# A change to a kernel

A Trainium2 kernel in raw Bass. Each change is traced through the code before it is run; then its result is given, and at the end why.

## The inputs

From the reference program:

~~~python
D_MODEL = 1024
BATCH = 1
SEQ = 256
DEPTH = 2
N_A_LAYERS = DEPTH // 2
N_B_LAYERS = DEPTH - N_A_LAYERS
N_DENSE_LAYERS = (DEPTH + 1) // 2
N_MOE_LAYERS = DEPTH // 2
MLA_HEADS = 8
MLA_NOPE = 64
MLA_ROPE = 32
MLA_V = 64
MLA_QK = MLA_NOPE + MLA_ROPE
MLA_Q_LORA = 384
MLA_KV_LORA = 256
ROPE_BASE = 10000.0
SB_HEADS = 16
SB_KV_HEADS = 4
SB_GROUP = SB_HEADS // SB_KV_HEADS
SB_HEAD_DIM = 64
D_FF = 2816
N_EXPERTS = 8
TOP_K = 2
D_FF_EXPERT = 2816
PLE_DIM = 256
Q_BLOCK = 128
EPS = 1e-6
kernel_name = "yoco_mla_stickbreaking_moe_ple"
~~~

The reference program's inputs, by name, type and shape:

~~~text
x: float32 [1, 256, 1024]
p: float32 [2, 1, 256, 256]
positions: int32 [1, 256]
norm_attn_a: float32 [1, 1024]
w_a_in: float32 [1, 1024, 672]
norm_q_lat: float32 [1, 384]
norm_kv_lat: float32 [1, 256]
w_q_up: float32 [1, 384, 768]
w_kv_up: float32 [1, 256, 1024]
qk_norm_q: float32 [1, 96]
qk_norm_k: float32 [1, 96]
w_a_out: float32 [1, 512, 1024]
norm_kv_shared: float32 [1024]
w_kv_shared: float32 [1024, 512]
norm_attn_b: float32 [1, 1024]
w_q_b: float32 [1, 1024, 1024]
w_o_b: float32 [1, 1024, 1024]
norm_ffn: float32 [2, 1024]
w_ffn_gu: float32 [1, 1024, 5632]
w_ffn_down: float32 [1, 2816, 1024]
w_router: float32 [1, 1024, 8]
w_exp_gu: float32 [1, 8, 1024, 5632]
w_exp_down: float32 [1, 8, 2816, 1024]
norm_ple: float32 [2, 1024]
w_ple_gate: float32 [2, 1024, 1024]
w_ple_up: float32 [2, 256, 1024]
~~~

## The kernel

This version passes the check below. Parts that the changes do not touch are left out, as marked.

~~~python
from contextlib import ExitStack
import math
import numpy as np
import concourse.bass as bass
from concourse import mybir
F32 = mybir.dt.float32
F32R = mybir.dt.float32r
I32 = mybir.dt.int32
ALU = mybir.AluOpType
ACT = mybir.ActivationFunctionType
AX = mybir.AxisListType
P = 128
D = 1024
T = 256
NT = T // P
KD = D // P
EPS = 1e-6
HA, NOPE, ROPE, VD = 8, 64, 32, 64
HALF = ROPE // 2
QK = NOPE + ROPE
QL, KVL = 384, 256
NLAT = (QL + KVL) // P
ROPE_BASE = 10000.0
HB, G, HD = 16, 4, 64
FF = 2816
GW = 256
NG = FF // GW
# ... lines 28 to 32 left out
NSPLIT = 3
NEG = -1.0e30
G_ATTN_A, G_FFN, G_PLE, G_KVS, G_ATTN_B, G_LAT = 0, 8, 24, 40, 48, 56
NGAIN = G_LAT + NLAT
def ring_plan():
    order = [("a_in", u) for u in range(3)] + [("q_up", 0), ("q_up", 1), ("kv_up", 0)]
    order += [("a_out", u) for u in range(2)]
    def swiglu(gu, down):
        units = []
        for g in range(NG):
            units += [(gu, 2 * g), (gu, 2 * g + 1)]
            if g:
# ... lines 45 to 51 stand in the diff
    expert = swiglu("gu", "down")
# ... lines 53 to 55 left out
def build(nc, a, out):
    order, expert_units, tail, FRONT = ring_plan()
    UNITS = len(expert_units)
    place = {k: i for i, k in enumerate(order)}
# ... lines 60 to 62 left out
    def sb(name, shape, dt=F32, stack=None):
        return (stack or es).enter_context(nc.sbuf_tensor(name, shape, dt))
    def sem(name):
        return es.enter_context(nc.semaphore(name))
    ps = es.enter_context(nc.psum_tensor("ps", [P, 8, 512], F32))
    ring = sb("ring", [P, NSLOT, SLOT])
    h = sb("h", [P, NT, D])
    hs = sb("hs", [P, NT, D])
    hnT = sb("hnT", [P, KD, T])
    junk = sb("junk", [P, D])
    ident = sb("ident", [P, P])
    lower = sb("lower", [P, P])
    before = sb("before", [P, P])
# ... lines 76 to 79 left out
    gains_raw = sb("gains_raw", [NGAIN, P])
    gainT = sb("gainT", [P, NGAIN])
    pT = sb("pT", [P, 2, 2, T])
# ... lines 83 to 89 stand in the diff
    maskA = sb("maskA", [P, 3 * P], F32, ph)
    gq = sb("gq", [P, 2, QK], F32, ph)
    pos_i = sb("pos_i", [P, NT], I32, ph)
# ... lines 93 to 98 left out
    lat_sq = sb("lat_sq", [P, 2, NT], F32, ph)
    lat_rstd = sb("lat_rstd", [P, 2, NT], F32, ph)
# ... lines 101 to 105 left out
    qk_sq = sb("qk_sq", [P, 2, NT, HA], F32, ph)
    qk_rstd = sb("qk_rstd", [P, 2, NT, HA], F32, ph)
# ... lines 108 to 116 left out
    oTA = sb("oTA", [P, 4, T], F32, ph)
    ph.close()
    ph = ExitStack()
# ... lines 120 to 126 left out
    d_high = sb("d_high", [P, 2, T], F32R, dense_parts)
    d_low = sb("d_low", [P, 2, T], F32R, dense_parts)
# ... lines 129 to 153 left out
    last = ExitStack()
# ... lines 155 to 159 left out
    ph = ExitStack()
    sig0 = sb("sig0", [P, NT, D], F32, ph)
    ph.close()
    sig = (sig0, sig1)
    ph = ExitStack()
    hnT2 = sb("hnT2", [P, KD, T], F32, ph)
    negT = sb("negT", [P, P], F32, ph)
# ... lines 167 to 181 stand in the diff
    a_ready, lat_sq_done, lat_scaled, lat_T, latT_done = map(
        sem, ("a_ready", "lat_sq_done", "lat_scaled", "lat_T", "latT_done"))
    q_done, kv_done, kpe_spread, qkv_copied, qk_ready = map(
        sem, ("q_done", "kv_done", "kpe_spread", "qkv_copied", "qk_ready"))
    qk_T, qT_done, kT_done = map(sem, ("qk_T", "qT_done", "kT_done"))
    sc_ready, sc_read, exp_done, probs_ready, probs_T, probsT_done, oA_ready, oTA_done, a_out_ready, o_b_ready = map(
# ... lines 188 to 197 stand in the diff
        sem, ("lg_ready", "top_done", "gexp_done", "picked_done", "pos_ready", "route_done"))
    e_pick, e_pick_g, e_pickT, e_pickT_done, e_xg, e_xg_full, e_xg_high, e_xg_low, e_gu_half, e_gu, e_silu_done, e_act_done = map(
        sem, ("e_pick", "e_pick_g", "e_pickT", "e_pickT_done", "e_xg", "e_xg_full", "e_xg_high", "e_xg_low", "e_gu_half", "e_gu", "e_silu_done", "e_act_done"))
    e_T, e_high_done, e_low_done, e_down, e_y_low, e_y_high, e_scat, e_added = map(
        sem, ("e_T", "e_high_done", "e_low_done", "e_down", "e_y_low", "e_y_high", "e_scat", "e_added"))
# ... lines 203 to 205 left out
    def view(pos, k, n):
        return slot_of_unit(pos)[:, 0:k * n].rearrange("p (k n) -> p k n", k=k)
# ... lines 208 to 212 left out
    DENSE = place[("ffn_gu", 0)]
# ... lines 214 to 219 left out
    def arrivals(units, slot, first=0):
        return sum(16 * (2 if name in TWO_LOADS else 1) for i, (name, _) in enumerate(units) if (first + i) % NSLOT == slot)
    def landed_wait(eng, pos, n=None, units=expert_units):
# ... lines 223 to 228 left out
    def unit_dma(sp_, name, u, pos, e=None):
# ... lines 230 to 243 left out
        elif name == "down":
            w = a["w_exp_down"][0, bass.ds(e, 1)].rearrange("e k n -> (e k) n")
            dst, src = view(pos, 2, D), rows(w, 2 * u, 2 * u + 2)
        else:
            w, per, n, kk = src3[name]
            k0, k1 = per * u, min(per * (u + 1), kk)
            dst, src = view(pos, k1 - k0, n), rows(w, k0, k1)
            if name in TWO_LOADS:
                for k in range(2):
                    sp_.dma_start(dst[:, k:k + 1], src[:, k:k + 1]).then_inc(landed[pos % NSLOT], 16)
                return
# ... lines 255 to 272 stand in the diff
    @block.sync
# ... lines 274 to 281 stand in the diff
            unit_dma(sp_, *order[pos], pos)
        def next_loads(n, units, e=None):
            for i, (name, u) in enumerate(units):
                sp_.wait_ge(low_done, n * UNITS + (UNITS + i - NSLOT + 1))
# ... lines 286 to 310 left out
        def link(ins):
            chain[0] += 1
            ins.then_inc(pool_chain, 1)
            pool.wait_ge(pool_chain, chain[0])
# ... lines 315 to 318 left out
        link(pool.affine_select(out=lower[:], in_=ones[:], compare_op=ALU.is_ge, fill=0.0, base=0,
                                pattern=[[-1, P]], channel_multiplier=1))
# ... lines 321 to 338 left out
    def _(act):
        chain = [0]
        def link(ins):
            chain[0] += 1
            ins.then_inc(act_chain, 1)
            act.wait_ge(act_chain, chain[0])
        def load_ln_exp():
            act.preload_act_table_set("natural_log_exp_and_others")
        def rsqrt_seed(r, dst):
# ... lines 348 to 390 stand in the diff
               .then_inc(qkv_copied, 1)
        act.wait_ge(kv_done, 1)
        for t in range(NT):
# ... lines 394 to 400 stand in the diff
        def highs(dst, i):
            for c in range(4):
                act.wait_ge(hn_ready, 4 * i + c + 1)
                t, half = c // 2, c % 2
                act.copy(dst[:, 4 * half:4 * half + 4, t * P:(t + 1) * P], hnT[:, 4 * half:4 * half + 4, t * P:(t + 1) * P]).then_inc(hn_high_done, 1)
        scale = 1.0 / math.sqrt(QK)
# ... lines 407 to 446 left out
        for g in range(NG):
# ... lines 448 to 456 left out
            for f in range(2):
                act.wait_ge(d_act_done, 2 * g + f + 1)
                if g:
                    act.wait_ge(d_down, g)
                act.copy(d_high[:, f, :], d_h[:, f, :]).then_inc(d_high_done, 1)
            high(3 * g + 4 if g < NG - 1 else UNITS - 1)
# ... lines 463 to 495 stand in the diff
            act.activation(gexp[:, t, :], lg[:, t, :], ACT.Exp, bias=ntop[:, t:t + 1]).then_inc(gexp_done, 1)
        def xg_high_part(k):
            act.wait_ge(e_xg_full, k + 1)
            act.copy(xg_high[:], junk[:].rearrange("p (k n) -> p k n", k=KD)).then_inc(e_xg_high, 1)
# ... lines 500 to 541 left out
                act.reg_add(passes, passes, 1)
# ... lines 543 to 555 stand in the diff
        def link(ins):
            chain[0] += 1
            ins.then_inc(dve_chain, 1)
            dve.wait_ge(dve_chain, chain[0])
# ... lines 560 to 578 left out
                link(dve.tensor_scalar(r, r, math.pi / 2, None, ALU.add))
# ... lines 580 to 587 stand in the diff
                n = src.shape[1]
                ins = dve.tensor_scalar(mean_sq[:, r, c:c + n], src, 1.0 / width, EPS, ALU.mult, ALU.add)
                c += n
            ins.then_inc(mean_ready, 1)
        def refine(r, y):
            m, w = mean_sq[:, r, 0:y.shape[1]], newton[:, 0:y.shape[1]]
            dve.wait_ge(seed_ready, r + 1)
            link(dve.tensor_tensor(w, y, y, ALU.mult))
# ... lines 596 to 622 stand in the diff
            dve.tensor_copy(kpe[:, t, :], ps[:, 2 * t + 1, KVL:KVL + ROPE]).then_inc(lat_scaled, 1)
        dve.wait_ge(lat_scaled, NT)
        dve.tensor_copy(qk[:, 1, :, :, NOPE:], bc(kpe[:, :, :].unsqueeze(2), [P, NT, HA, ROPE])).then_inc(kpe_spread, 1)
# ... lines 626 to 632 left out
        for w in range(2):
            dve.wait_ge(qkv_copied, 2 * w + 2)
            for t in range(NT):
# ... lines 636 to 643 stand in the diff
            x = qk[:, w].rearrange("p t h c -> p (t h) c")
            link(dve.tensor_tensor(x, x, bc(qk_rstd[:, w].rearrange("p t h -> p (t h)").unsqueeze(2), [P, NT * HA, QK]), ALU.mult))
# ... lines 646 to 677 left out
        for j in range(5):
            if j < 4:
# ... lines 680 to 689 stand in the diff
            dve.tensor_tensor(w_low[:, i % NSPLIT, :], slot_of_unit(pos), w_high[:, i % NSPLIT, :].bitcast(F32), ALU.subtract)\
               .then_inc(low_done, 1)
        def lows(high_part, dst, i):
            for c in range(4):
                dve.wait_ge(hn_high_done, 4 * i + c + 1)
# ... lines 695 to 702 stand in the diff
        for g in range(NG):
            if g < NG - 1:
                low(3 * g + 2)
            for f in range(2):
# ... lines 707 to 709 left out
                dve.tensor_tensor(d_h[:, f, :], d_silu[:, f, :], ps[:, 5 + 2 * f, 0:T], ALU.mult).then_inc(d_act_done, 1)
            if g < NG - 1:
                low(3 * g + 3)
            for f in range(2):
# ... lines 714 to 731 stand in the diff
            ins = dve.tensor_copy(kTB[HD:2 * HD, g, :], src)
        ins.then_inc(kTB_done, 1)
# ... lines 734 to 768 stand in the diff
# ... lines 769 to 786 left out
        link(dve.scalar_tensor_tensor(out=slot_of[:, :, 0:E], in0=ps[:, 1, 0:NT * E].rearrange("p (t e) -> p t e", t=NT), scalar=1.0,
                                      in1=picked[:], op0=ALU.add, op1=ALU.mult))
# ... lines 789 to 845 left out
        with dve.Fori(0, E) as e:
            many = dve.value_load(counts[0:1, bass.ds(e, 1)], min_val=0, max_val=T)
            with dve.If(many > CAP):
# ... lines 849 to 852 left out
# ... lines 853 to 890 stand in the diff
            nk = min(3, KD - 3 * u)
            w = view(pos, nk, QL + KVL + ROPE)
            for kk in range(nk):
                k = 3 * u + kk
                for t in range(NT):
                    lhsT = hnT[:, k, t * P:(t + 1) * P]
# ... lines 897 to 904 stand in the diff
# ... lines 905 to 944 left out
        for j in range(4):
# ... lines 946 to 958 left out
            for hh in range(2):
# ... lines 960 to 963 left out
# ... lines 964 to 984 stand in the diff
            pe.matmul(out, high_l, low_r, start=False, stop=False)
            return pe.matmul(out, low_l, high_r, start=False, stop=last)
        def parts(i, k, n):
            return [w[:, i % NSPLIT, 0:k * n].rearrange("p (k n) -> p k n", k=k) for w in (w_high, w_low)]
        def d_gate_up(i, u, g):
            pe.wait_ge(low_done, i + 1)
            wh, wl = parts(i, 4, 2 * GW)
            for f in range(2):
                if u == 0 and g:
                    pe.wait_ge(d_act_done, 2 * (g - 1) + f + 1)
                for s in range(2):
                    cols = slice(s * GW + f * P, s * GW + (f + 1) * P)
# ... lines 997 to 1000 left out
                if u == 0 and f == 1:
                    ins.then_inc(d_gu_half, 1)
                if u == 1:
                    ins.then_inc(d_gu if f else d_gu_first, 1)
# ... lines 1005 to 1069 stand in the diff
                for par in range(2):
                    r = slice(par * HD, (par + 1) * HD)
                    pe.matmul(ps[:, par, t * 256:(t + 1) * 256], kTB[r, g, t * P:(t + 1) * P], qTB[r, 2 * g:2 * g + 2, t * P:(t + 1) * P],
                              start=True, stop=True)
            for par in range(2):
                r = slice(par * HD, (par + 1) * HD)
                ins = pe.matmul(ps[:, 2 + par, 0:256], kTB[r, g, 0:P], qTB[r, 2 * g:2 * g + 2, P:T], start=True, stop=True)
# ... lines 1077 to 1083 stand in the diff
                pe.matmul(ps[:, 6, par * 256:(par + 1) * 256], lower[:], s[:, 1024 + par * 256:1024 + (par + 1) * 256], start=True, stop=False)
                ins = pe.matmul(ps[:, 6, par * 256:(par + 1) * 256], ones[:], s[:, par * 512 + 256:(par + 1) * 512], start=False, stop=True)
            ins.then_inc(sum_ready, 1)
        def heads(g):
# ... lines 1088 to 1094 stand in the diff
                pe.matmul(ps[r, 7, 0:256], vt[0], s[:, par * 512:par * 512 + 256], start=True, stop=True)
                pe.matmul(ps[r, 7, 256:512], vt[1], s[:, par * 512 + 256:(par + 1) * 512], start=True, stop=False)
                ins = pe.matmul(ps[r, 7, 256:512], vt[0], s[:, 1024 + par * 256:1024 + (par + 1) * 256], start=False, stop=True)
# ... lines 1098 to 1114 stand in the diff
        for t in range(NT):
# ... lines 1116 to 1195 left out
        with pe.Fori(0, E) as e:
            many = pe.value_load(counts[0:1, bass.ds(e, 1)], min_val=0, max_val=T)
            with pe.If(many > CAP):
                n = pe.snap(passes)
                gather(n + 1)
# ... lines 1201 to 1224 stand in the diff
        "w_router", "w_exp_gu", "w_exp_down", "norm_ple", "w_ple_gate", "w_ple_up"]
# ... lines 1226 to 1239 left out
~~~

## The check

Each version is built for the chip and then run in the instruction-level simulator with its race detector on. The run must end, and the outputs must be finite and agree with the reference within bounds. A version can fail by a data race, a semaphore race, a deadlock, NaN or inf, wrong values, a read of memory that it has not written, or a refusal by the build. The simulator fills memory that was never written with NaN and refuses most reads of bytes that still belong to an earlier tile.

## Change 1, to the kernel above

~~~diff
--- before.py
+++ after.py
@@ -45,7 +45,7 @@
                 units.append((down, g - 1))
         return units + [(down, NG - 1)]
     order += swiglu("ffn_gu", "ffn_down")
-    order += [("ple_gate0", u) for u in range(4)] + [("ple_up0", 0)]
+    order += [("ple_up0", 0)] + [("ple_gate0", u) for u in range(4)]
     order += [("kv_shared", u) for u in range(2)] + [("q_b", u) for u in range(4)]
     order += [("o_b", u) for u in range(4)]
     front = len(order)
@@ -83,7 +83,7 @@
     wr = sb("wr", [P, KD, E])
     sumsq = sb("sumsq", [P, 6, NT])
     rstd = sb("rstd", [P, 6, NT])
-    mean_sq = sb("mean_sq", [P, 8, 2 * NT * HA])
+    mean_sq = sb("mean_sq", [P, 6 * NT + 2, 2 * NT * HA])
     newton = sb("newton", [P, 2 * NT * HA])
     ph = ExitStack()
     p_in = sb("p_in", [P, 2, NT, 256], F32, ph)
@@ -167,15 +167,15 @@
     qTB = sb("qTB", [P, KD, T], F32, ph)
     kTB = sb("kTB", [P, G, T], F32, ph)
     vB = sb("vB", [P, NT, G * HD], F32, ph)
-    zm = sb("zm", [P, 2, 1536], F32, ph)
-    sp = sb("sp", [P, 2, 1536], F32, ph)
+    zm = sb("zm", [P, 3, 1536], F32, ph)
+    sp = sb("sp", [P, 3, 1536], F32, ph)
     oTB = sb("oTB", [P, KD, T], F32, ph)
     ph.close()
     x_in, gains_in, qkg_in, pos_in, p_inS, wr_in = map(sem, ("x_in", "gains_in", "qkg_in", "pos_in", "p_arrived", "wr_in"))
     landed = [sem(f"landed{i}") for i in range(NSLOT)]
     pool_chain, dve_chain, act_chain = map(sem, ("pool_chain", "dve_chain", "act_chain"))
     ident_ready, consts_ready, masks_b_ready = map(sem, ("ident_ready", "consts_ready", "masks_b_ready"))
-    small_T, pT_done = map(sem, ("small_T", "pT_done"))
+    gains_T, gains_read, p_T, pT_done = map(sem, ("gains_T", "gains_read", "p_T", "pT_done"))
     sq_done, mean_ready, seed_ready, hs_done, hT_done, hnT_done, h_updated = map(
         sem, ("sq_done", "mean_ready", "seed_ready", "hs_done", "hT_done", "hnT_done", "h_updated"))
     angles_done, trig_done = map(sem, ("angles_done", "trig_done"))
@@ -188,10 +188,10 @@
         sem, ("sc_ready", "sc_read", "exp_done", "probs_ready", "probs_T", "probsT_done", "oA_ready", "oTA_done", "a_out_ready", "o_b_ready"))
     high_done, low_done = map(sem, ("high_done", "low_done"))
     hn_ready, hn_high_done, hn_low_done = map(sem, ("hn_ready", "hn_high_done", "hn_low_done"))
-    d_gu_half, d_gu_first, d_gu, d_silu_done, d_act_done, d_high_done, d_low_done, d_down = map(
-        sem, ("d_gu_half", "d_gu_first", "d_gu", "d_silu_done", "d_act_done", "d_high_done", "d_low_done", "d_down"))
-    gate_ready, up_ready, sig_done = map(sem, ("gate_ready", "up_ready", "sig_done"))
-    kv_ready, qB_ready, kTB_done, vB_done, qTB_done = map(sem, ("kv_ready", "qB_ready", "kTB_done", "vB_done", "qTB_done"))
+    d_gu_half, d_gu_first, d_gu, d_silu_done, d_act_done, d_high_done, d_low_done, d_down, d_sum_ready = map(
+        sem, ("d_gu_half", "d_gu_first", "d_gu", "d_silu_done", "d_act_done", "d_high_done", "d_low_done", "d_down", "d_sum_ready"))
+    gate_ready, gate1_used, up_ready, sig_done = map(sem, ("gate_ready", "gate1_used", "up_ready", "sig_done"))
+    k_ready, v_ready, qB_ready, kTB_done, vB_done, qTB_done = map(sem, ("k_ready", "v_ready", "qB_ready", "kTB_done", "vB_done", "qTB_done"))
     z_ready, zm_done, ln_done, sp_done, sum_ready, w_done, att_done, oB_ready, oTB_done = map(
         sem, ("z_ready", "zm_done", "ln_done", "sp_done", "sum_ready", "w_done", "att_done", "oB_ready", "oTB_done"))
     lg_ready, top_done, gexp_done, picked_done, pos_ready, route_done = map(
@@ -255,18 +255,22 @@
         sp_.dma_start(dst, src).then_inc(landed[pos % NSLOT], 16)
     def released(name, u):
         return {
-            "a_in": (a_ready, u + 1), "q_up": (q_done, 1), "kv_up": (kv_done, 1), "a_out": (a_out_ready, u + 1),
-            "ffn_gu": (d_gu if u % 2 else d_gu_half, u // 2 + 1), "ffn_down": (d_down, u + 1), "ple_gate0": (gate_ready, u + 1),
-            "ple_up0": (up_ready, 1), "kv_shared": (kv_ready, 2), "q_b": (qB_ready, 4), "o_b": (o_b_ready, u + 1),
+            "a_in": (a_ready, u + 1), "q_up": (q_done, 1), "kv_up": (kv_done, 1), "a_out": (a_out_ready, NT),
+            "ffn_gu": (d_gu if u % 2 else d_gu_half, u // 2 + 1), "ffn_down": (d_down, u + 1), "ple_gate0": (gate_ready, NT),
+            "ple_up0": (up_ready, NT), "kv_shared": (v_ready, NT), "q_b": (qB_ready, 4), "o_b": (o_b_ready, NT),
             "gu": (e_gu if u % 2 else e_gu_half, u // 2 + 1), "down": (e_down, u + 1),
-            "ple_up1": (up_ready, 2), "ple_gate1": (gate_ready, 5 + u),
+            "ple_up1": (up_ready, 2 * NT), "ple_gate1": (gate1_used, u + 1),
         }[name]
     def bc(ap, shape):
         return ap.to_broadcast(shape)
     def banks(b0, b1):
         return ps[:, b0:b1, :].rearrange("p b n -> p (b n)")
     block = es.enter_context(nc.Block())
-    RS_NORM, RS_LAT, RS_QK = (0, 3, 4, 5, 6, 7), 1, 2
+    R_LAT, R_QK = NT, NT + 1
+    def norm_bank(k, t):
+        return 2 if k == 3 and t else 4 + 2 * t
+    def r_norm(k, t):
+        return NT * k + t + (2 if k else 0)
     G_PICK = 5
     def epos(name, u):
         return FRONT + eplace[(name, u)]
@@ -274,8 +278,20 @@
     def _(sp_):
         for t in range(NT):
             sp_.dma_start(h[:, t, :], a["x"][0, t * P:(t + 1) * P, :]).then_inc(x_in, 16)
+        for i, (w, n, r0) in enumerate((
+            ("norm_attn_a", 8, G_ATTN_A), ("norm_ffn", 16, G_FFN), ("norm_ple", 16, G_PLE), ("norm_attn_b", 8, G_ATTN_B),
+            ("norm_q_lat", 3, G_LAT), ("norm_kv_lat", 2, G_LAT + 3),
+        )):
+            sp_.dma_start(gains_raw[r0:r0 + n, :], a[w].rearrange("l (k d) -> (l k) d", d=P)).then_inc(gains_in, 16)
+        sp_.dma_start(gains_raw[G_KVS:G_KVS + 8, :], a["norm_kv_shared"].rearrange("(k d) -> k d", d=P)).then_inc(gains_in, 16)
+        sp_.dma_start(pos_i[:, :], a["positions"].rearrange("b (t p) -> p (b t)", p=P), allow_slow_non_contiguous=True).then_inc(pos_in, 16)
         for u in range(6):
             unit_dma(sp_, *order[u], u)
+        sp_.dma_start(gq[:, 0, :], a["qk_norm_q"].to_broadcast([P, QK])).then_inc(qkg_in, 16)
+        sp_.dma_start(gq[:, 1, :], a["qk_norm_k"].to_broadcast([P, QK])).then_inc(qkg_in, 16)
+        for i in range(2):
+            sp_.dma_start(p_in[:, i], a["p"][i, 0].rearrange("(t p) c -> p t c", p=P)).then_inc(p_inS, 16)
+        sp_.dma_start(wr[:, :, :], a["w_router"][0].rearrange("(k p) e -> p k e", p=P)).then_inc(wr_in, 16)
         for pos in range(6, FRONT):
             if pos >= NSLOT:
                 sp_.wait_ge(*raw_free(pos - NSLOT))
@@ -348,43 +364,33 @@
             act.wait_ge(mean_ready, r + 1)
             link(act.activation(dst, mean_sq[:, r, 0:dst.shape[1]], ACT.Ln))
             act.activation(dst, dst, ACT.Exp, scale=-0.5).then_inc(seed_ready, 1)
+        def norm_tile(k, t):
+            if k == 0:
+                act.wait_ge(x_in, 16 * (t + 1))
+            elif k < 5:
+                act.wait_ge(h_updated, 2 * (k - 1) + t + 1)
+            if NT * k + t:
+                act.wait_ge(sq_done, NT * k + t)
+            act.activation(junk[:], h[:, t, :], ACT.Square, accum_out=sumsq[:, k, t:t + 1]).then_inc(sq_done, 1)
+            rsqrt_seed(r_norm(k, t), rstd[:, k, t:t + 1])
         def norm(k):
             for t in range(NT):
-                if k == 0:
-                    act.wait_ge(x_in, 16 * NT)
-                elif k <= 4:
-                    act.wait_ge(h_updated, 2 * (k - 1) + t + 1) if k != 4 else act.wait_ge(h_updated, 6 + t + 1)
-                if NT * k + t:
-                    act.wait_ge(sq_done, NT * k + t)
-                act.activation(junk[:], h[:, t, :], ACT.Square, accum_out=sumsq[:, k, t:t + 1]).then_inc(sq_done, 1)
-            rsqrt_seed(RS_NORM[k], rstd[:, k, :])
-        for i, (w, n, r0) in enumerate((
-            ("norm_attn_a", 8, G_ATTN_A), ("norm_ffn", 16, G_FFN), ("norm_ple", 16, G_PLE), ("norm_attn_b", 8, G_ATTN_B),
-            ("norm_q_lat", 3, G_LAT), ("norm_kv_lat", 2, G_LAT + 3),
-        )):
-            act.dma_start(gains_raw[r0:r0 + n, :], a[w].rearrange("l (k d) -> (l k) d", d=P)).then_inc(gains_in, 16)
-        act.dma_start(gains_raw[G_KVS:G_KVS + 8, :], a["norm_kv_shared"].rearrange("(k d) -> k d", d=P)).then_inc(gains_in, 16)
-        act.dma_start(pos_i[:, :], a["positions"].rearrange("b (t p) -> p (b t)", p=P), allow_slow_non_contiguous=True).then_inc(pos_in, 16)
-        act.dma_start(gq[:, 0, :], a["qk_norm_q"].to_broadcast([P, QK])).then_inc(qkg_in, 16)
-        act.dma_start(gq[:, 1, :], a["qk_norm_k"].to_broadcast([P, QK])).then_inc(qkg_in, 16)
-        for i in range(2):
-            act.dma_start(p_in[:, i], a["p"][i, 0].rearrange("(t p) c -> p t c", p=P)).then_inc(p_inS, 16)
-        act.dma_start(wr[:, :, :], a["w_router"][0].rearrange("(k p) e -> p k e", p=P)).then_inc(wr_in, 16)
+                norm_tile(k, t)
         load_ln_exp()
         norm(0)
         act.wait_ge(angles_done, 1)
         act.activation(sincos[:].rearrange("p s t i -> p (s t i)"), red[:].rearrange("p s t i -> p (s t i)"), ACT.Sin).then_inc(trig_done, 1)
         load_ln_exp()
-        for i in range(2):
-            act.wait_ge(small_T, 2 + i)
-            act.copy(pT[:, i].rearrange("p c t -> p (c t)"), ps[:, 1 + i, :]).then_inc(pT_done, 1)
         act.wait_ge(a_ready, 3)
         for t in range(NT):
             if t:
                 act.wait_ge(lat_sq_done, 2)
             act.activation(junk[:, 0:QL], ps[:, 2 * t, 0:QL], ACT.Square, accum_out=lat_sq[:, 0, t:t + 1]).then_inc(lat_sq_done, 1)
             act.activation(junk[:, QL:QL + KVL], ps[:, 2 * t + 1, 0:KVL], ACT.Square, accum_out=lat_sq[:, 1, t:t + 1]).then_inc(lat_sq_done, 1)
-        rsqrt_seed(RS_LAT, lat_rstd[:].rearrange("p a t -> p (a t)"))
+        rsqrt_seed(R_LAT, lat_rstd[:].rearrange("p a t -> p (a t)"))
+        for i in range(2):
+            act.wait_ge(p_T, i + 1)
+            act.copy(pT[:, i].rearrange("p c t -> p (c t)"), ps[:, 6 + i, :]).then_inc(pT_done, 1)
         act.wait_ge(q_done, 1)
         for t in range(NT):
             act.copy(qk[:, 0, t].rearrange("p (b h) c -> p b (h c)", b=2), ps[:, 2 * t:2 * t + 2, 0:4 * QK])\
@@ -394,7 +400,7 @@
             kv = banks(4 + 2 * t, 6 + 2 * t).rearrange("p (h c) -> p h c", c=NOPE + VD)
             act.copy(qk[:, 1, t, :, 0:NOPE], kv[:, :, 0:NOPE])
             act.copy(va[:, t], kv[:, :, NOPE:]).then_inc(qkv_copied, 1)
-        rsqrt_seed(RS_QK, qk_rstd[:].rearrange("p a t h -> p (a t h)"))
+        rsqrt_seed(R_QK, qk_rstd[:].rearrange("p a t h -> p (a t h)"))
         act.wait_ge(qk_T, 4)
         for j in range(4):
             act.copy(qkT[:, 0, 2 * j:2 * j + 2, :].rearrange("p h t -> p (h t)"), ps[0:QK, j, :]).then_inc(qT_done, 1)
@@ -463,33 +469,35 @@
         load_ln_exp()
         norm(2)
         act.preload_act_table(ACT.Sigmoid)
-        def sigmoids(i):
-            act.wait_ge(gate_ready, 4 * i + 4)
-            for t in range(NT):
-                act.activation(sig[i][:, t, :], banks(4 * i + 2 * t, 4 * i + 2 * t + 2), ACT.Sigmoid).then_inc(sig_done, 1)
-        sigmoids(0)
-        load_ln_exp()
-        norm(3)
-        act.wait_ge(kv_ready, 2)
+        def sigmoid(i, t):
+            act.wait_ge(gate_ready, 2 * i + t + 1)
+            act.activation(sig[i][:, t, :], banks(4 + 2 * t, 6 + 2 * t), ACT.Sigmoid).then_inc(sig_done, 1)
+        for t in range(NT):
+            sigmoid(0, t)
+            load_ln_exp()
+            norm_tile(3, t)
+            if t == 0:
+                act.preload_act_table(ACT.Sigmoid)
+        act.wait_ge(v_ready, NT)
         act.copy(vB[:].rearrange("p t d -> p (t d)"), ps[:, 1, :]).then_inc(vB_done, 1)
         for b in range(4):
             act.wait_ge(qB_ready, b + 1)
             act.mul(qTB[:, 2 * b:2 * b + 2, :].rearrange("p c t -> p (c t)"), ps[:, 4 + b, :], HD ** -0.5).then_inc(qTB_done, 1)
         def soft(g):
             act.wait_ge(zm_done, g + 1)
-            if g >= 2:
-                act.wait_ge(oB_ready, g - 1)
-            link(act.activation(sp[:, g % 2], zm[:, g % 2], ACT.Abs))
-            link(act.activation(sp[:, g % 2], sp[:, g % 2], ACT.Exp, scale=-1.0))
-            act.activation(sp[:, g % 2], sp[:, g % 2], ACT.Ln, bias=1.0).then_inc(ln_done, 1)
+            if g >= 3:
+                act.wait_ge(oB_ready, g - 2)
+            link(act.activation(sp[:, g % 3], zm[:, g % 3], ACT.Abs))
+            link(act.activation(sp[:, g % 3], sp[:, g % 3], ACT.Exp, scale=-1.0))
+            act.activation(sp[:, g % 3], sp[:, g % 3], ACT.Ln, bias=1.0).then_inc(ln_done, 1)
         def weights_of(g):
             act.wait_ge(w_done, g + 1)
-            act.activation(sp[:, g % 2], zm[:, g % 2], ACT.Exp).then_inc(att_done, 1)
-        for g in range(G + 1):
-            if g < G:
-                soft(g)
-            if g:
-                weights_of(g - 1)
+            act.activation(sp[:, g % 3], zm[:, g % 3], ACT.Exp).then_inc(att_done, 1)
+        for step in range(G + 2):
+            if step >= 2:
+                weights_of(step - 2)
+            if step < G:
+                soft(step)
         norm(4)
         act.wait_ge(top_done, 1)
         for t in range(NT):
@@ -543,13 +551,15 @@
         n = act.snap(passes)
         high(2, n, tail)
         load_ln_exp()
-        act.wait_ge(e_added, n * 2)
-        norm(5)
+        for t in range(NT):
+            act.wait_ge(e_added, n * 2 - (1 - t))
+            norm_tile(5, t)
         act.preload_act_table(ACT.Sigmoid)
         high(3, n, tail)
         highs(hn_high, 1)
         high(4, n, tail)
-        sigmoids(1)
+        for t in range(NT):
+            sigmoid(1, t)
     @block.vector
     def _(dve):
         chain = [0]
@@ -580,8 +590,9 @@
         rf = red[:].rearrange("p s t i -> p (s t i)")
         PIF = 3.1415925
         dve.tensor_scalar(rf, rf, PIF, -PIF, ALU.min, ALU.max).then_inc(angles_done, 1)
-        dve.wait_ge(small_T, 1)
-        link(dve.tensor_copy(gainT[:], ps[:, 0, 0:NGAIN]))
+        dve.wait_ge(gains_T, 1)
+        dve.tensor_copy(gainT[:], ps[:, 0, 0:NGAIN]).then_inc(gains_read, 1)
+        dve.wait_ge(gains_read, 1)
         def means(r, parts):
             c = 0
             for src, width in parts:
@@ -596,27 +607,38 @@
             link(dve.tensor_tensor(w, w, m, ALU.mult))
             link(dve.tensor_scalar(w, w, -0.5, 1.5, ALU.mult, ALU.add))
             link(dve.tensor_tensor(y, y, w, ALU.mult))
-        def norm(k, gain, dst=hnT, gain2=None, signal=hnT_done):
-            dve.wait_ge(sq_done, NT * (k + 1))
-            means(RS_NORM[k], ((sumsq[:, k, :], D),))
-            refine(RS_NORM[k], rstd[:, k, :])
-            for t in range(NT):
+        def norm(k, gain, update, dst=hnT, gain2=None, signal=hnT_done):
+            def root(t):
+                refine(r_norm(k, t), rstd[:, k, t:t + 1])
                 dve.tensor_scalar(hs[:, t, :], h[:, t, :], rstd[:, k, t:t + 1], None, ALU.mult).then_inc(hs_done, 1)
-            for t in range(NT):
+            def mean(t):
+                dve.wait_ge(sq_done, NT * k + t + 1)
+                means(r_norm(k, t), ((sumsq[:, k, t:t + 1], D),))
+            def turned(t):
                 for half in range(2):
                     f = 2 * t + half
                     dve.wait_ge(hT_done, 4 * k + f + 1)
-                    src = ps[:, 4 + f, :].rearrange("p (c n) -> p c n", c=4)
+                    src = ps[:, norm_bank(k, t) + half, :].rearrange("p (c n) -> p c n", c=4)
                     for d, g in ((dst, gain), (hnT2, gain2)):
                         if g is None:
                             continue
                         gg = bc(gainT[:, g + 4 * half:g + 4 * half + 4].unsqueeze(2), [P, 4, P])
                         ins = dve.tensor_tensor(d[:, 4 * half:4 * half + 4, t * P:(t + 1) * P], src, gg, ALU.mult)
                     ins.then_inc(signal, 1)
-        norm(0, G_ATTN_A)
+            update(0)
+            mean(0)
+            root(0)
+            update(1)
+            mean(1)
+            turned(0)
+            root(1)
+            turned(1)
+        def no_update(t):
+            pass
+        norm(0, G_ATTN_A, no_update)
         dve.wait_ge(lat_sq_done, 2 * NT)
-        means(RS_LAT, ((lat_sq[:, 0, :], QL), (lat_sq[:, 1, :], KVL)))
-        refine(RS_LAT, lat_rstd[:].rearrange("p a t -> p (a t)"))
+        means(R_LAT, ((lat_sq[:, 0, :], QL), (lat_sq[:, 1, :], KVL)))
+        refine(R_LAT, lat_rstd[:].rearrange("p a t -> p (a t)"))
         for t in range(NT):
             dve.tensor_scalar(lat[:, t, 0:QL], ps[:, 2 * t, 0:QL], lat_rstd[:, 0, t:t + 1], None, ALU.mult)
             dve.tensor_scalar(lat[:, t, QL:], ps[:, 2 * t + 1, 0:KVL], lat_rstd[:, 1, t:t + 1], None, ALU.mult)
@@ -636,8 +658,8 @@
                 sq = sq_heads[:].rearrange("p (h c) -> p h c", c=QK)
                 link(dve.tensor_tensor(sq, qk[:, w, t], qk[:, w, t], ALU.mult))
                 link(dve.tensor_reduce(qk_sq[:, w, t, :], sq, AX.X, ALU.add))
-        means(RS_QK, ((qk_sq[:].rearrange("p a t h -> p (a t h)"), QK),))
-        refine(RS_QK, qk_rstd[:].rearrange("p a t h -> p (a t h)"))
+        means(R_QK, ((qk_sq[:].rearrange("p a t h -> p (a t h)"), QK),))
+        refine(R_QK, qk_rstd[:].rearrange("p a t h -> p (a t h)"))
         dve.wait_ge(qkg_in, 32)
         dve.wait_ge(trig_done, 1)
         for w in range(2):
@@ -680,10 +702,11 @@
                 mask_max(j)
             if j:
                 normalise(j - 1)
-        def add_to_h(ready, count):
-            dve.wait_ge(ready, count)
-            for t in range(NT):
+        def add_to_h(ready):
+            def update(t):
+                dve.wait_ge(ready, t + 1)
                 dve.tensor_tensor(h[:, t, :], h[:, t, :], banks(2 * t, 2 * t + 2), ALU.add).then_inc(h_updated, 1)
+            return update
         def low(i, n=None, units=None):
             pos = DENSE + i if n is None else FRONT + i
             dve.wait_ge(high_done, i + 1 if n is None else n * UNITS + (UNITS + i + 1))
@@ -695,8 +718,7 @@
                 t, half = c // 2, c % 2
                 at = (slice(None), slice(4 * half, 4 * half + 4), slice(t * P, (t + 1) * P))
                 dve.tensor_tensor(dst[at], hnT[at], high_part[at].bitcast(F32), ALU.subtract).then_inc(hn_low_done, 1)
-        add_to_h(a_out_ready, 2)
-        norm(1, G_FFN, signal=hn_ready)
+        norm(1, G_FFN, add_to_h(a_out_ready), signal=hn_ready)
         lows(dn_high, dn_low, 0)
         low(0)
         low(1)
@@ -714,18 +736,16 @@
                 dve.wait_ge(d_high_done, 2 * g + f + 1)
                 dve.tensor_tensor(d_low[:, f, :], d_h[:, f, :], d_high[:, f, :].bitcast(F32), ALU.subtract).then_inc(d_low_done, 1)
             low(3 * g + 4 if g < NG - 1 else UNITS - 1)
-        add_to_h(d_down, NG)
-        norm(2, G_PLE)
+        norm(2, G_PLE, add_to_h(d_sum_ready))
         def ple(i):
-            dve.wait_ge(up_ready, i + 1)
-            for t in range(NT):
+            def update(t):
+                dve.wait_ge(up_ready, 2 * i + t + 1)
                 dve.wait_ge(sig_done, 2 * i + t + 1)
-                b = 4 - 4 * i + 2 * t
-                link(dve.tensor_tensor(sig[i][:, t, :], sig[i][:, t, :], banks(b, b + 2), ALU.mult))
+                link(dve.tensor_tensor(sig[i][:, t, :], sig[i][:, t, :], banks(2 * t, 2 * t + 2), ALU.mult))
                 dve.tensor_tensor(h[:, t, :], h[:, t, :], sig[i][:, t, :], ALU.add).then_inc(h_updated, 1)
-        ple(0)
-        norm(3, G_ATTN_B, hnT, G_KVS)
-        dve.wait_ge(kv_ready, 1)
+            return update
+        norm(3, G_ATTN_B, ple(0), hnT, G_KVS)
+        dve.wait_ge(k_ready, NT)
         for g in range(G):
             src = ps[HD * (g % 2):HD * (g % 2) + HD, 0, (g // 2) * T:(g // 2 + 1) * T]
             dve.tensor_copy(kTB[0:HD, g, :], src)
@@ -734,35 +754,34 @@
         dve.wait_ge(masks_b_ready, 1)
         def mask_z(g):
             dve.wait_ge(z_ready, g + 1)
-            if g >= 2:
-                dve.wait_ge(att_done, g - 1)
-            dve.tensor_tensor(zm[:, g % 2, 0:1024].rearrange("p (b q) -> p b q", q=P), banks(0, 2).rearrange("p (b q) -> p b q", q=P),
+            if g >= 3:
+                dve.wait_ge(att_done, g - 2)
+            dve.tensor_tensor(zm[:, g % 3, 0:1024].rearrange("p (b q) -> p b q", q=P), banks(0, 2).rearrange("p (b q) -> p b q", q=P),
                               bc(negT[:].unsqueeze(1), [P, 8, P]), ALU.add)
-            dve.tensor_copy(zm[:, g % 2, 1024:].rearrange("p (b q) -> p b q", b=2), ps[:, 2:4, 0:256]).then_inc(zm_done, 1)
+            dve.tensor_copy(zm[:, g % 3, 1024:].rearrange("p (b q) -> p b q", b=2), ps[:, 2:4, 0:256]).then_inc(zm_done, 1)
         def softplus(g):
             dve.wait_ge(ln_done, g + 1)
-            dve.scalar_tensor_tensor(out=sp[:, g % 2], in0=zm[:, g % 2], scalar=0.0, in1=sp[:, g % 2],
+            dve.scalar_tensor_tensor(out=sp[:, g % 3], in0=zm[:, g % 3], scalar=0.0, in1=sp[:, g % 3],
                                      op0=ALU.max, op1=ALU.add).then_inc(sp_done, 1)
         def log_weights(g):
             dve.wait_ge(sum_ready, g + 1)
-            dve.tensor_tensor(zm[:, g % 2, :], zm[:, g % 2, :], banks(4, 7), ALU.subtract).then_inc(w_done, 1)
+            dve.tensor_tensor(zm[:, g % 3, :], zm[:, g % 3, :], banks(4, 7), ALU.subtract).then_inc(w_done, 1)
         def out_heads(g):
             dve.wait_ge(oB_ready, g + 1)
             for t in range(NT):
                 ins = dve.tensor_copy(oTB[:, 2 * g:2 * g + 2, t * P:(t + 1) * P],
                                       ps[:, 7, t * 256:(t + 1) * 256].rearrange("p (c q) -> p c q", c=2))
             ins.then_inc(oTB_done, 1)
-        for g in range(G + 1):
-            if g < G:
-                mask_z(g)
-            if g:
-                log_weights(g - 1)
-            if g < G:
-                softplus(g)
-            if g:
-                out_heads(g - 1)
-        add_to_h(o_b_ready, 4)
-        norm(4, G_FFN + 8)
+        for step in range(G + 2):
+            if step >= 2:
+                log_weights(step - 2)
+            if step < G:
+                mask_z(step)
+            if 1 <= step <= G:
+                softplus(step - 1)
+            if step >= 2:
+                out_heads(step - 2)
+        norm(4, G_FFN + 8, add_to_h(o_b_ready))
         dve.wait_ge(lg_ready, 1)
         link(dve.tensor_copy(lg[:].rearrange("p t e -> p (t e)"), ps[:, 0, 0:NT * E]))
         for t in range(NT):
@@ -853,38 +872,37 @@
                 dve.reg_add(passes, passes, 1)
         n = dve.snap(passes)
         low(2, n)
-        norm(5, G_PLE + 8, signal=hn_ready)
+        norm(5, G_PLE + 8, no_update, signal=hn_ready)
         low(3, n)
         lows(hn_high, hn_low, 1)
         low(4, n)
-        ple(1)
+        for t in range(NT):
+            ple(1)(t)
     @block.tensor
     def _(pe):
         def wait_unit(pos):
             landed_wait(pe, pos)
         pe.wait_ge(ident_ready, 1)
         pe.wait_ge(gains_in, 16 * 7)
-        pe.transpose(ps[:, 0, 0:NGAIN], gains_raw[:, :], ident[0:NGAIN, 0:NGAIN]).then_inc(small_T, 1)
-        pe.wait_ge(p_inS, 32)
-        for i in range(2):
-            for c in range(2):
-                for t in range(NT):
-                    ins = pe.transpose(ps[:, 1 + i, c * T + t * P:c * T + (t + 1) * P], p_in[:, i, t, c * P:(c + 1) * P], ident[:])
-            ins.then_inc(small_T, 1)
+        pe.transpose(ps[:, 0, 0:NGAIN], gains_raw[:, :], ident[0:NGAIN, 0:NGAIN]).then_inc(gains_T, 1)
+        def turn_tile(k, t):
+            pe.wait_ge(hs_done, NT * k + t + 1)
+            for half in range(2):
+                for c in range(4):
+                    kk = 4 * half + c
+                    ins = pe.transpose(ps[:, norm_bank(k, t) + half, c * P:(c + 1) * P], hs[:, t, kk * P:(kk + 1) * P], ident[:])
+                ins.then_inc(hT_done, 1)
+        def wait_turned(k, t):
+            if k in (1, 5):
+                pe.wait_ge(hn_low_done, (0 if k == 1 else 4) + 2 * t + 2)
+            else:
+                pe.wait_ge(hnT_done, 4 * k + 2 * t + 2 - (4 if k > 1 else 0))
         def norm(k):
             for t in range(NT):
-                pe.wait_ge(hs_done, NT * k + t + 1)
-                for half in range(2):
-                    for c in range(4):
-                        kk = 4 * half + c
-                        ins = pe.transpose(ps[:, 4 + 2 * t + half, c * P:(c + 1) * P], hs[:, t, kk * P:(kk + 1) * P], ident[:])
-                    ins.then_inc(hT_done, 1)
-            if k in (1, 5):
-                pe.wait_ge(hn_low_done, 4 * (1 if k == 1 else 2))
-            else:
-                pe.wait_ge(hnT_done, 4 * (k + 1) - (4 if k > 1 else 0))
+                turn_tile(k, t)
+            wait_turned(k, NT - 1)
         norm(0)
-        pe.wait_ge(pT_done, 2)
+        pe.wait_ge(gains_read, 1)
         for u in range(3):
             pos = place[("a_in", u)]
             wait_unit(pos)
@@ -897,8 +915,16 @@
                     pe.matmul(ps[:, 2 * t, 0:QL], lhsT, w[:, kk, 0:QL], start=(k == 0), stop=(k == KD - 1))
                     ins = pe.matmul(ps[:, 2 * t + 1, 0:KVL + ROPE], lhsT, w[:, kk, QL:], start=(k == 0), stop=(k == KD - 1))
             ins.then_inc(a_ready, 1)
+        pe.wait_ge(p_inS, 32)
+        for i in range(2):
+            for c in range(2):
+                for t in range(NT):
+                    ins = pe.transpose(ps[:, 6 + i, c * T + t * P:c * T + (t + 1) * P], p_in[:, i, t, c * P:(c + 1) * P], ident[:])
+            ins.then_inc(p_T, 1)
         for t in range(NT):
             pe.wait_ge(lat_scaled, t + 1)
+            if t:
+                pe.wait_ge(pT_done, 2)
             for c in range(NLAT):
                 b = 4 + 2 * t + c // 4
                 ins = pe.transpose(ps[:, b, (c % 4) * P:(c % 4 + 1) * P], lat[:, t, c * P:(c + 1) * P], ident[:])
@@ -964,21 +990,19 @@
                 pe.matmul(o[:, P:], va[:, 0, hd, :], pt[:, P:2 * P], start=True, stop=False)
                 ins = pe.matmul(o[:, P:], va[:, 1, hd, :], pt[:, 2 * P:], start=False, stop=True)
             ins.then_inc(oA_ready, 1)
-        def project(name, units, src, nk, ready):
-            for u in range(units):
-                pos = place[(name, u)]
-                wait_unit(pos)
-                w = view(pos, 2, D)
-                for kk in range(2):
-                    k = 2 * u + kk
-                    for t in range(NT):
-                        for half in range(2):
-                            ins = pe.matmul(ps[:, 2 * t + half, :], src[:, k, t * P:(t + 1) * P], w[:, kk, half * 512:(half + 1) * 512],
-                                            start=(k == 0), stop=(k == nk - 1))
-                ins.then_inc(ready, 1)
+        def project_tile(name, t, b0, src, nk, ready):
+            for k in range(nk):
+                pos = place[(name, k // 2)]
+                if t == 0 and k % 2 == 0:
+                    wait_unit(pos)
+                for half in range(2):
+                    ins = pe.matmul(ps[:, b0 + half, :], src[:, k, t * P:(t + 1) * P], view(pos, 2, D)[:, k % 2, half * 512:(half + 1) * 512],
+                                    start=(k == 0), stop=(k == nk - 1))
+            ins.then_inc(ready, 1)
         pe.wait_ge(sc_read, 8)
         pe.wait_ge(oTA_done, 2)
-        project("a_out", 2, oTA, 4, a_out_ready)
+        for t in range(NT):
+            project_tile("a_out", t, 2 * t, oTA, 4, a_out_ready)
         norm(1)
         def passes3(out, high_l, low_l, high_r, low_r, first, last):
             pe.matmul(out, high_l, high_r, start=first, stop=False)
@@ -1005,65 +1029,70 @@
         def d_down_part(i, g):
             pe.wait_ge(low_done, i + 1)
             wh, wl = parts(i, 2, D)
-            for f in range(2):
-                pe.wait_ge(d_low_done, 2 * g + f + 1)
+            def product(f, t, last=False):
+                tok = slice(t * P, (t + 1) * P)
+                for half in range(2):
+                    cols = slice(half * 512, (half + 1) * 512)
+                    ins = passes3(ps[:, 2 * t + half, :], d_high[:, f, tok], d_low[:, f, tok], wh[:, f, cols], wl[:, f, cols],
+                                  g == 0 and f == 0, last)
+                return ins
+            if g < NG - 1:
+                for f in range(2):
+                    pe.wait_ge(d_low_done, 2 * g + f + 1)
+                    for t in range(NT):
+                        ins = product(f, t)
+                ins.then_inc(d_down, 1)
+            else:
+                pe.wait_ge(d_low_done, 2 * NG)
                 for t in range(NT):
-                    tok = slice(t * P, (t + 1) * P)
-                    for half in range(2):
-                        cols = slice(half * 512, (half + 1) * 512)
-                        ins = passes3(ps[:, 2 * t + half, :], d_high[:, f, tok], d_low[:, f, tok], wh[:, f, cols], wl[:, f, cols],
-                                      g == 0 and f == 0, g == NG - 1 and f == 1)
-            ins.then_inc(d_down, 1)
+                    product(0, t)
+                    product(1, t, last=True).then_inc(d_sum_ready, 1)
         for i, (name, u) in enumerate(order[DENSE:DENSE_END]):
             if name == "ffn_gu":
                 d_gate_up(i, u % 2, u // 2)
             else:
                 d_down_part(i, u)
-        def ple_up(i, w, b0):
-            for t in range(NT):
-                for half in range(2):
-                    for c in range(2):
-                        ins = pe.matmul(ps[:, b0 + 2 * t + half, :], pT[:, i, c, t * P:(t + 1) * P], w[:, c, half * 512:(half + 1) * 512],
-                                        start=(c == 0), stop=(c == 1))
+        def ple_up(i, w, t):
+            for half in range(2):
+                for c in range(2):
+                    ins = pe.matmul(ps[:, 2 * t + half, :], pT[:, i, c, t * P:(t + 1) * P], w[:, c, half * 512:(half + 1) * 512],
+                                    start=(c == 0), stop=(c == 1))
             ins.then_inc(up_ready, 1)
-        norm(2)
-        for u in range(4):
-            wait_unit(place[("ple_gate0", u)])
-            w = view(place[("ple_gate0", u)], 2, D)
-            for kk in range(2):
-                k = 2 * u + kk
-                for t in range(NT):
-                    for half in range(2):
-                        ins = pe.matmul(ps[:, 2 * t + half, :], hnT[:, k, t * P:(t + 1) * P], w[:, kk, half * 512:(half + 1) * 512],
-                                        start=(k == 0), stop=(k == KD - 1))
-            ins.then_inc(gate_ready, 1)
         wait_unit(place[("ple_up0", 0)])
-        ple_up(0, view(place[("ple_up0", 0)], 2, D), 4)
-        norm(3)
+        for t in range(NT):
+            pe.wait_ge(h_updated, 2 + t + 1)
+            ple_up(0, view(place[("ple_up0", 0)], 2, D), t)
+            turn_tile(2, t)
+        for t in range(NT):
+            wait_turned(2, t)
+            project_tile("ple_gate0", t, 4 + 2 * t, hnT, KD, gate_ready)
         pkv = [place[("kv_shared", u)] for u in range(2)]
-        pe.wait_ge(sig_done, 2)
-        wait_unit(pkv[0])
-        wait_unit(pkv[1])
-        for c in range(2):
+        pqb = [place[("q_b", u)] for u in range(4)]
+        for t in range(NT):
+            turn_tile(3, t)
+            wait_turned(3, t)
+            tok = slice(t * P, (t + 1) * P)
+            for pos in (pkv if t == 0 else ()):
+                wait_unit(pos)
+            for c in range(2):
+                for k in range(KD):
+                    ins = pe.matmul(ps[:, 0, c * T + t * P:c * T + (t + 1) * P], view(pkv[k // 4], 4, 512)[:, k % 4, c * P:(c + 1) * P],
+                                    hnT2[:, k, tok], start=(k == 0), stop=(k == KD - 1))
+            ins.then_inc(k_ready, 1)
             for k in range(KD):
-                ins = pe.matmul(ps[:, 0, c * T:(c + 1) * T], view(pkv[k // 4], 4, 512)[:, k % 4, c * P:(c + 1) * P], hnT2[:, k, :],
+                ins = pe.matmul(ps[:, 1, t * 256:(t + 1) * 256], hnT2[:, k, tok], view(pkv[k // 4], 4, 512)[:, k % 4, 256:512],
                                 start=(k == 0), stop=(k == KD - 1))
-        ins.then_inc(kv_ready, 1)
-        for t in range(NT):
-            for k in range(KD):
-                ins = pe.matmul(ps[:, 1, t * 256:(t + 1) * 256], hnT2[:, k, t * P:(t + 1) * P], view(pkv[k // 4], 4, 512)[:, k % 4, 256:512],
-                                start=(k == 0), stop=(k == KD - 1))
-        ins.then_inc(kv_ready, 1)
-        pqb = [place[("q_b", u)] for u in range(4)]
-        for u in range(4):
-            wait_unit(pqb[u])
-        for c in range(KD):
-            for k in range(KD):
-                ins = pe.matmul(ps[:, 4 + c // 2, (c % 2) * T:(c % 2 + 1) * T], view(pqb[k // 2], 2, D)[:, k % 2, c * P:(c + 1) * P],
-                                hnT[:, k, :], start=(k == 0), stop=(k == KD - 1))
-            if c % 2:
-                ins.then_inc(qB_ready, 1)
+            ins.then_inc(v_ready, 1)
+            for pos in (pqb if t == 0 else ()):
+                wait_unit(pos)
+            for c in range(KD):
+                for k in range(KD):
+                    ins = pe.matmul(ps[:, 4 + c // 2, (c % 2) * T + t * P:(c % 2) * T + (t + 1) * P],
+                                    view(pqb[k // 2], 2, D)[:, k % 2, c * P:(c + 1) * P], hnT[:, k, tok], start=(k == 0), stop=(k == KD - 1))
+                if t and c % 2:
+                    ins.then_inc(qB_ready, 1)
         def z_scores(g):
+            pe.wait_ge(qTB_done, g + 1)
             if g:
                 pe.wait_ge(zm_done, g)
             for t in range(NT):
@@ -1077,7 +1106,11 @@
             ins.then_inc(z_ready, 1)
         def key_sums(g):
             pe.wait_ge(sp_done, g + 1)
-            s = sp[:, g % 2]
+            if g:
+                pe.wait_ge(w_done, g)
+            else:
+                pe.wait_ge(qTB_done, 4)
+            s = sp[:, g % 3]
             for par in range(2):
                 pe.matmul(ps[:, 4 + par, :], lower[:], s[:, par * 512:(par + 1) * 512], start=True, stop=True)
             for par in range(2):
@@ -1088,7 +1121,7 @@
             pe.wait_ge(att_done, g + 1)
             if g:
                 pe.wait_ge(oTB_done, g)
-            s = sp[:, g % 2]
+            s = sp[:, g % 3]
             vt = [vB[:, t, g * HD:(g + 1) * HD] for t in range(NT)]
             for par in range(2):
                 r = slice(par * HD, (par + 1) * HD)
@@ -1098,17 +1131,17 @@
             ins.then_inc(oB_ready, 1)
         pe.wait_ge(kTB_done, 1)
         pe.wait_ge(vB_done, 1)
-        pe.wait_ge(qTB_done, 4)
-        for g in range(G + 1):
-            if g < G:
-                z_scores(g)
-            if g:
-                heads(g - 1)
-            if g < G:
-                key_sums(g)
+        for step in range(G + 2):
+            if step < G:
+                z_scores(step)
+            if step >= 2:
+                heads(step - 2)
+            if 1 <= step <= G:
+                key_sums(step - 1)
         pe.wait_ge(oTB_done, G)
         pe.wait_ge(zm_done, G)
-        project("o_b", 4, oTB, KD, o_b_ready)
+        for t in range(NT):
+            project_tile("o_b", t, 2 * t, oTB, KD, o_b_ready)
         norm(4)
         pe.wait_ge(wr_in, 16)
         pe.wait_ge(h_updated, 8)
@@ -1201,24 +1234,29 @@
                 expert_pass(n, n + 1, None)
                 pe.reg_add(passes, passes, 1)
         n = pe.snap(passes)
-        pe.wait_ge(e_added, n * 2)
         pe.wait_ge(high_done, n * UNITS + (UNITS + 1))
         landed_wait(pe, FRONT, n, tail)
-        ple_up(1, view(FRONT, 2, D), 0)
-        norm(5)
+        pe.wait_ge(e_added, n * 2)
+        for t in range(NT):
+            ple_up(1, view(FRONT, 2, D), t)
+            turn_tile(5, t)
+        wait_turned(5, NT - 1)
         for u in range(4):
             i = tplace[("ple_gate1", u)]
             pe.wait_ge(low_done, n * UNITS + (UNITS + i + 1))
             wh, wl = parts(i, 2, D)
-            for kk in range(2):
-                k = 2 * u + kk
-                for t in range(NT):
-                    tok = slice(t * P, (t + 1) * P)
+            for t in range(NT):
+                tok = slice(t * P, (t + 1) * P)
+                for kk in range(2):
+                    k = 2 * u + kk
                     for half in range(2):
                         cols = slice(half * 512, (half + 1) * 512)
                         ins = passes3(ps[:, 4 + 2 * t + half, :], hn_high[:, k, tok], hn_low[:, k, tok], wh[:, kk, cols], wl[:, kk, cols],
                                       k == 0, k == KD - 1)
-            ins.then_inc(gate_ready, 1)
+                if u == 3:
+                    ins.then_inc(gate_ready, 1)
+            if u < 3:
+                ins.then_inc(gate1_used, 1)
     es.close()
 _INS = ["x", "p", "positions", "norm_attn_a", "w_a_in", "norm_q_lat", "norm_kv_lat", "w_q_up", "w_kv_up", "qk_norm_q", "qk_norm_k",
         "w_a_out", "norm_kv_shared", "w_kv_shared", "norm_attn_b", "w_q_b", "w_o_b", "norm_ffn", "w_ffn_gu", "w_ffn_down",
~~~

### Trace

1. Hunks in order.
- `order`: `ple_up0` goes ahead of `ple_gate0`.
- `mean_sq`: 8 rows become 14. `zm`, `sp`: 2 slots become 3.
- Semaphores: `gains_T`, `gains_read`, `p_T`, `d_sum_ready`, `gate1_used`, `k_ready`, `v_ready` are new; `small_T` and `kv_ready` go.
- `released`: new counts. New `R_LAT`, `R_QK`, `norm_bank`, `r_norm`.
- SP: takes over the small loads from ACT.
- ACT: `norm_tile` per token tile, with `x_in` waited per tile; p copies moved to banks 6, 7; `sigmoid` per tile; attention B in `G + 2` steps; tail per tile.
- DVE: `norm` takes `update` and interleaves tiles; `ple` uses banks 0-3; three-slot attention.
- PE: `turn_tile`, `wait_turned`, `project_tile`, split last down, K/V/Q projection per tile, three-stage attention, tail per tile.

2. Do the seed rows agree? `r_norm(0,t)` gives 0, 1; `R_LAT` is 2, `R_QK` is 3; k=1 gives 4, 5; k=5 gives 12, 13. Fourteen rows suffice. DVE increments `mean_ready` in the order mean(0), mean(1), so `mean_ready >= r + 1` names the right row. ACT tile 0 asks for row 0 before squaring tile 1; DVE issues `mean(0)` after `sq_done` 1. No cycle.

3. Small loads. Seven gain DMAs against `16 * 7`, two of p against 32, two of gq against 32: each wait asks for the whole total. The gain transpose uses bank 0, and `gains_read` 1 precedes the a_in matmuls there. The p transposes write banks 6, 7 after `hnT_done` 4, so norm 0 has been read out; `pT_done` 2 precedes the tile 1 latent transposes in banks 6, 7.

4. The x load. SP issues both tiles:
`sp_.dma_start(h[:, t, :], ...).then_inc(x_in, 16)` for t = 0 and 1, on one semaphore, with nothing between them. The old ACT code waited `16 * NT` = 32. The new code has `act.wait_ge(x_in, 16 * (t + 1))`, so tile 0 waits for 16. Can 16 be reached without tile 0 whole? Each DMA has 128 partitions and runs on 16 SDMA engines, each posting its own +1. The Trainium skill, on why a DMA increments by 16, says that two DMAs in flight on one semaphore can fill each other's count, and that completion is not FIFO per issuing engine. Example: tile 0 has 12 engines done and tile 1 has 4; `x_in` is 16 and the wait passes while four engines' shares of `h[:, 0, :]` have not landed. The Square then reads `h[:, 0, :]`. Is another wait on the path? `sq_done` is skipped for NT*k + t = 0, and no other wait on x stands in `norm_tile`. DVE's `root(0)` read of h follows only through `seed_ready`, which derives from this same wait. The 16 is a partial threshold that increments of either DMA can meet. This remains open as a fault.

5. Are other new partial waits of that kind? `e_added` at `n * 2 - (1 - t)` is, by its name and its two per pass, a compute count; its increments stand in left-out lines. The remaining per-tile thresholds (`h_updated`, `hs_done`, `a_out_ready`, `up_ready` and others like them) come from one in-order engine each. Only `x_in` is fed by DMAs in flight together.

6. Norm 3 and aliasing. `sig0` and `hnT2` each begin a stack at the same place, 8 KiB each. `turned(0)` writes `hnT2`; by then `update(1)` has read `sig0`, and `mean(1)` waits `sq_done` 8, which needs `h_updated` 6. Closed. Banks: turn of tile 0 uses 4, 5 after `sig_done` 1; tile 1 uses 2, 3 after `update(1)` read them. Q for tile 0 writes 4-7 after `hnT_done` 10, which follows `sig_done` 2.

7. K, V, Q projections. Bank 0 takes four complete groups one after another; `start` clears bits, not data, and no group is open beside another. DVE reads bank 0 at `k_ready` 2, ACT bank 1 at `v_ready` 2. `qB_ready` rises only for t = 1 and odd c, so bank 4+b is finished. Two kv and four q units are resident together, six slots; SP loads six units before any release test, so six slots exist at least, though NSLOT is left out.

8. Last down part. `d_down` now stops at 10, while `released("ffn_down", 10)` names 11. The printed dense waits need at most `d_down` 10 (`if g: act.wait_ge(d_down, g)`). `raw_free` and the body of `high` are left out; the printed `next_loads` frees raw slots by `low_done`. No printed line waits for 11. `d_sum_ready` 1 and 2 come once per tile, with both f products done.

9. Attention B, first steps. Step 1: z(1), `key_sums(0)` after `sp_done` 1, from DVE step 1. Step 2: DVE `log_weights(0)` gives `w_done` 1, ACT gives `att_done` 1, PE z(2), `heads(0)`, then `key_sums(1)` with `w_done` 1 and `sp_done` 2. Step 3: `mask_z(3)` reuses zm slot 0 after `att_done` 1, `soft(3)` reuses sp slot 0 after `oB_ready` 1. Step 5 drains `heads(3)` after `att_done` 4. `key_sums(0)` waits `qTB_done` 4 before banks 4-6, and `heads(0)` on bank 7 follows it. No cycle and no bank shared.

10. PLE and tail. `ple_up(0,t)` writes banks 2t after `h_updated` 3+t, hence after DVE's sum read. `gate_ready` is 1, 2 for layer 0 and 3, 4 in the tail, matching `2 * i + t + 1`. `up_ready` ends at 4, matching `2 * NT`. `gate1_used` reaches 3; split slot reuse by the five tail units needs at most unit 1, whose count is 1. `hn_low_done` 8 closes the tail transposes.

11. Space: zm and sp add 12 KiB, mean_sq 768 bytes; NSLOT and many buffers are left out, so no sum can be formed.

12. Weighing. The one fault followed to an end is `x_in >= 16` over two concurrent DMAs on one semaphore. It is met at the first norm, ahead of everything else, and what a detector would name is a wait that different increments can meet; the unordered read of `h[:, 0, :]` is its consequence. The unseen uses of `d_down` 11 and the space total are lesser risks. The forecast is a semaphore race on `x_in`.

Verdict before the run: it fails with a semaphore race (chance of passing: 13 in 100).

### Result

The version failed with a semaphore race.

~~~text
SemaphoreRace: Activation (I-1172) waits for semaphore $100 x_in >= 16, which can be met by SP (I-52) (incremented it to 16) and also by SP (I-53) (incremented it to 32): on hardware the wait may pass after either.
~~~

## Trying a fix

Step 4 of the trace already found this fault. Activation's I-1172 is the tile 0 wait `x_in >= 16`; SP's I-52 and I-53 are the two `h[:, t, :]` loads, which bring it to 16 and 32. One semaphore for each load names the tile and keeps the per-tile wait.

~~~diff
--- before.py
+++ after.py
@@ -172,5 +172,6 @@
     oTB = sb("oTB", [P, KD, T], F32, ph)
     ph.close()
-    x_in, gains_in, qkg_in, pos_in, p_inS, wr_in = map(sem, ("x_in", "gains_in", "qkg_in", "pos_in", "p_arrived", "wr_in"))
+    x_in = [sem(f"x_in{t}") for t in range(NT)]
+    gains_in, qkg_in, pos_in, p_inS, wr_in = map(sem, ("gains_in", "qkg_in", "pos_in", "p_arrived", "wr_in"))
     landed = [sem(f"landed{i}") for i in range(NSLOT)]
     pool_chain, dve_chain, act_chain = map(sem, ("pool_chain", "dve_chain", "act_chain"))
@@ -278,5 +279,5 @@
     def _(sp_):
         for t in range(NT):
-            sp_.dma_start(h[:, t, :], a["x"][0, t * P:(t + 1) * P, :]).then_inc(x_in, 16)
+            sp_.dma_start(h[:, t, :], a["x"][0, t * P:(t + 1) * P, :]).then_inc(x_in[t], 16)
         for i, (w, n, r0) in enumerate((
             ("norm_attn_a", 8, G_ATTN_A), ("norm_ffn", 16, G_FFN), ("norm_ple", 16, G_PLE), ("norm_attn_b", 8, G_ATTN_B),
@@ -367,5 +368,5 @@
         def norm_tile(k, t):
             if k == 0:
-                act.wait_ge(x_in, 16 * (t + 1))
+                act.wait_ge(x_in[t], 16)
             elif k < 5:
                 act.wait_ge(h_updated, 2 * (k - 1) + t + 1)
~~~

Each of the two semaphores now receives a single DMA's 16, so a wait for 16 means that this tile has landed whole, and no other load can meet it. The patch adds one semaphore and no tile. Open risks are a use of `x_in` in left-out lines, the left-out increments behind the new per-tile wait on `e_added`, and a left-out wait for `d_down` 11. All other printed waits on these input loads ask for whole totals, so a pass is likely. Chance of passing: 79 in 100.

The patched version passed the check.

The run confirms the cause and the patch; the patched version was not run on a chip. The patch cures the fault: each load has a semaphore of its own, and the tile 0 wait still does not ask for tile 1. It gives up no overlap and no part of the change, at the price of one more semaphore. The printed lines show no other place to mend. The pass also settles the three open risks for this check.

## Why change 1 failed

The rule comes from the Trainium skill's account of why a DMA increments by 16: the engines finish independently, so a wait on a semaphore that two DMAs in flight share says which load has landed only at their full total. It asks for one semaphore per in-flight slot. Before the change, the wait for `16 * NT` = 32, the total of both loads, protected these lines.

A chip would be harmed too: ACT's Square of `h[:, 0, :]` could read partitions that have not landed, and DVE's scaling could follow it. The skill reports stale partitions seen on trn2 in such a program. This kernel on a chip: not run.

The trace in hindsight. The forecast was right, and by the true cause. Step 4 decided it.

Step 4, "follows only through `seed_ready`": false. `mean(0)` also waits directly for `sq_done` 1; both descend from the same ACT wait.

Step 5, "Only `x_in` is fed by DMAs in flight together": this holds for the per-tile thresholds that the step weighs, but not for every semaphore. Seven DMAs feed `gains_in`, and two each feed `qkg_in` and `p_inS`. Those waits ask for the full totals.

Left-out lines stand behind `e_added` in step 5, NSLOT in step 7, `raw_free` in step 8 and the space sum in step 11. The patched version passes with the per-tile `e_added` waits, with `d_down` ending at 10 and with the larger buffers, so these doubts are settled for the check.

To carry over. When a wait for the total of several DMAs on one semaphore is split into per-tile waits, check each smaller threshold. If another DMA that may be in flight can help reach it, give each load its own semaphore, issue the other DMA only after the first has landed, or keep the wait for the total.
